# Grouped-attention layers: keys projected in column layout instead of row projection plus transposes, and matmul order in the indexer projection

A Trainium2 kernel in Tile, reviewed for correctness before it was run.

## The reference

~~~python
import math
import jax, jax.numpy as jnp
from jax import lax
import numpy as np
D_MODEL = 2048
BATCH = 1
SEQ = 256
DEPTH = 4
N_MIXERS = 3
EPS = 1e-6
BLOCK = 128
NEG_INF = -1e30
N_BUCKETS = 32
MAX_DISTANCE = 128
N_BIAS_HEADS = 32
MEM_LEN = 256
MEM_HEADS = 4
MEM_HEAD_DIM = 256
MEM_WIDTH = MEM_HEADS * MEM_HEAD_DIM
SELF_WIDTH = D_MODEL
BRANCH_WIDTH = SELF_WIDTH + MEM_WIDTH
A_HEADS = 16
A_Q_LORA = 1536
A_KV_LORA = 512
A_NOPE = 128
A_ROPE = 64
A_V = 128
ROPE_THETA = 10000.0
A_IN = A_Q_LORA + A_KV_LORA + A_ROPE + MEM_WIDTH + BRANCH_WIDTH
B_HEADS = N_BIAS_HEADS
B_KV_HEADS = 4
B_HEAD_DIM = 64
IDX_HEADS = 16
IDX_DIM = 64
IDX_TOPK_MAX = 256
B_IN = (B_HEADS * B_HEAD_DIM + 2 * B_KV_HEADS * B_HEAD_DIM + IDX_HEADS * IDX_DIM
        + IDX_DIM + IDX_HEADS + MEM_WIDTH + BRANCH_WIDTH)
C_HEADS = N_BIAS_HEADS
C_KV_HEADS = 4
C_HEAD_DIM = 64
WINDOW = 128
C_IN = C_HEADS * C_HEAD_DIM + 2 * C_KV_HEADS * C_HEAD_DIM + MEM_WIDTH + BRANCH_WIDTH
N_A = (DEPTH + 2) // 3
N_B = (DEPTH + 1) // 3
N_C = DEPTH // 3
kernel_name = "hybrid_mla_dsa_swa_interleaved"
def _rmsnorm(x, g):
    xf = x.astype(jnp.float32)
    y = xf * lax.rsqrt(jnp.mean(xf * xf, axis=-1, keepdims=True) + EPS)
    return (y * g.astype(jnp.float32)).astype(x.dtype)
def _split(h, sizes):
    offs = [int(v) for v in np.cumsum(sizes)[:-1]]
    return jnp.split(h, offs, axis=-1)
def _rope(x):
    S, d = x.shape[1], x.shape[-1]
    inv = 1.0 / (ROPE_THETA ** (jnp.arange(0, d, 2, dtype=jnp.float32) / d))
    ang = jnp.arange(S, dtype=jnp.float32)[:, None] * inv[None, :]
    if x.ndim == 4:
        ang = ang[:, None, :]
    cos, sin = jnp.cos(ang), jnp.sin(ang)
    xf = x.astype(jnp.float32)
    x1, x2 = xf[..., : d // 2], xf[..., d // 2:]
    return jnp.concatenate([x1 * cos - x2 * sin, x2 * cos + x1 * sin], axis=-1).astype(x.dtype)
def _t5_bucket(rel):
    n = jnp.maximum(rel, 0)
    max_exact = N_BUCKETS // 2
    nf = jnp.maximum(n, 1).astype(jnp.float32)
    large = max_exact + (jnp.log(nf / max_exact) / math.log(MAX_DISTANCE / max_exact)
                         * (N_BUCKETS - max_exact)).astype(jnp.int32)
    large = jnp.minimum(large, N_BUCKETS - 1)
    return jnp.where(n < max_exact, n, large)
def _to_blocks(t):
    B, S = t.shape[0], t.shape[1]
    return t.reshape((B, S // BLOCK, BLOCK) + t.shape[2:]).swapaxes(0, 1)
def _from_blocks(o):
    nb, B = o.shape[0], o.shape[1]
    return o.swapaxes(0, 1).reshape((B, nb * BLOCK) + o.shape[3:])
def _mla_branch(h, w_in, q_norm, w_uq, kv_norm, w_ukv):
    B, S, _ = h.shape
    nb = S // BLOCK
    c_q, c_kv, k_rope, mq, gate = _split(h @ w_in, [A_Q_LORA, A_KV_LORA, A_ROPE, MEM_WIDTH, BRANCH_WIDTH])
    q = (_rmsnorm(c_q, q_norm) @ w_uq).reshape(B, S, A_HEADS, A_NOPE + A_ROPE)
    kv = (_rmsnorm(c_kv, kv_norm) @ w_ukv).reshape(B, S, A_HEADS, A_NOPE + A_V)
    q_nope, q_rope = q[..., :A_NOPE], _rope(q[..., A_NOPE:])
    k_nope, v = kv[..., :A_NOPE], kv[..., A_NOPE:]
    k_rope = _rope(k_rope)
    scale = (A_NOPE + A_ROPE) ** -0.5
    key_idx = jnp.arange(S)
    def block(args):
        qn, qr, start = args
        s = (jnp.einsum('bqhd,bkhd->bhqk', qn, k_nope, preferred_element_type=jnp.float32)
             + jnp.einsum('bqhd,bkd->bhqk', qr, k_rope, preferred_element_type=jnp.float32)) * scale
        causal = (start + jnp.arange(BLOCK))[:, None] >= key_idx[None, :]
        p = jax.nn.softmax(jnp.where(causal, s, NEG_INF), axis=-1)
        return jnp.einsum('bhqk,bkhd->bqhd', p.astype(v.dtype), v)
    o = lax.map(block, (_to_blocks(q_nope), _to_blocks(q_rope), jnp.arange(nb) * BLOCK))
    return _from_blocks(o).reshape(B, S, A_HEADS * A_V), mq, gate
def _dsa_branch(h, w_in, rel_bias):
    B, S, _ = h.shape
    nb = S // BLOCK
    k_top = min(IDX_TOPK_MAX, S // 4)
    G = B_HEADS // B_KV_HEADS
    q, k, v, iq, ik, iw, mq, gate = _split(h @ w_in, [
        B_HEADS * B_HEAD_DIM, B_KV_HEADS * B_HEAD_DIM, B_KV_HEADS * B_HEAD_DIM,
        IDX_HEADS * IDX_DIM, IDX_DIM, IDX_HEADS, MEM_WIDTH, BRANCH_WIDTH])
    q = q.reshape(B, S, B_KV_HEADS, G, B_HEAD_DIM)
    k = k.reshape(B, S, B_KV_HEADS, B_HEAD_DIM)
    v = v.reshape(B, S, B_KV_HEADS, B_HEAD_DIM)
    iq = iq.reshape(B, S, IDX_HEADS, IDX_DIM)
    key_idx = jnp.arange(S)
    gather = jax.vmap(lambda t, i: t[i])
    def block(args):
        qb, iqb, iwb, start = args
        qi = start + jnp.arange(BLOCK)
        dots = jnp.einsum('bqhd,bkd->bqhk', iqb, ik, preferred_element_type=jnp.float32) * IDX_DIM ** -0.5
        score = jnp.einsum('bqhk,bqh->bqk', jax.nn.relu(dots), iwb.astype(jnp.float32)) * IDX_HEADS ** -0.5
        score = jnp.where(qi[:, None] >= key_idx[None, :], score, NEG_INF)
        _, sel = lax.top_k(score, k_top)
        kg = gather(k, sel)
        vg = gather(v, sel)
        rel = qi[None, :, None] - sel
        bias = rel_bias[_t5_bucket(rel)].astype(jnp.float32)
        bias = bias.reshape(B, BLOCK, k_top, B_KV_HEADS, G).transpose(0, 1, 3, 4, 2)
        s = jnp.einsum('bqgjd,bqkgd->bqgjk', qb, kg, preferred_element_type=jnp.float32) * B_HEAD_DIM ** -0.5 + bias
        s = jnp.where((rel >= 0)[:, :, None, None, :], s, NEG_INF)
        p = jax.nn.softmax(s, axis=-1)
        return jnp.einsum('bqgjk,bqkgd->bqgjd', p.astype(vg.dtype), vg)
    o = lax.map(block, (_to_blocks(q), _to_blocks(iq), _to_blocks(iw), jnp.arange(nb) * BLOCK))
    return _from_blocks(o).reshape(B, S, B_HEADS * B_HEAD_DIM), mq, gate
def _swa_branch(h, w_in, sinks, rel_bias):
    B, S, _ = h.shape
    nb = S // BLOCK
    G = C_HEADS // C_KV_HEADS
    q, k, v, mq, gate = _split(h @ w_in, [
        C_HEADS * C_HEAD_DIM, C_KV_HEADS * C_HEAD_DIM, C_KV_HEADS * C_HEAD_DIM, MEM_WIDTH, BRANCH_WIDTH])
    q = q.reshape(B, S, C_KV_HEADS, G, C_HEAD_DIM)
    def band(t):
        tb = t.reshape(B, nb, BLOCK, C_KV_HEADS, C_HEAD_DIM)
        prev = jnp.concatenate([jnp.zeros_like(tb[:, :1]), tb[:, :-1]], axis=1)
        return jnp.concatenate([prev, tb], axis=2).swapaxes(0, 1)
    qi = jnp.arange(BLOCK)
    kj = jnp.arange(2 * BLOCK)
    rel = qi[:, None] + BLOCK - kj[None, :]
    in_window = (rel >= 0) & (rel < WINDOW)
    bias = rel_bias[_t5_bucket(rel)].astype(jnp.float32)
    bias = bias.reshape(BLOCK, 2 * BLOCK, C_KV_HEADS, G).transpose(2, 3, 0, 1)
    sink = sinks.astype(jnp.float32).reshape(C_KV_HEADS, G)[None, :, :, None, None]
    scale = C_HEAD_DIM ** -0.5
    def block(args):
        qb, kb, vb, start = args
        valid = in_window & ((start - BLOCK + kj) >= 0)[None, :]
        s = jnp.einsum('bqgjd,bkgd->bgjqk', qb, kb, preferred_element_type=jnp.float32) * scale + bias
        s = jnp.where(valid, s, NEG_INF)
        m = jnp.maximum(jnp.max(s, axis=-1, keepdims=True), sink)
        e = jnp.exp(s - m)
        p = e / (jnp.sum(e, axis=-1, keepdims=True) + jnp.exp(sink - m))
        return jnp.einsum('bgjqk,bkgd->bqgjd', p.astype(vb.dtype), vb)
    o = lax.map(block, (_to_blocks(q), band(k), band(v), jnp.arange(nb) * BLOCK))
    return _from_blocks(o).reshape(B, S, C_HEADS * C_HEAD_DIM), mq, gate
def _memory_attention(mq, mem_kv):
    B, S, _ = mq.shape
    mk, mv = jnp.split(mem_kv, 2, axis=-1)
    mq = mq.reshape(B, S, MEM_HEADS, MEM_HEAD_DIM)
    mk = mk.reshape(B, -1, MEM_HEADS, MEM_HEAD_DIM)
    mv = mv.reshape(B, -1, MEM_HEADS, MEM_HEAD_DIM)
    s = jnp.einsum('bqhd,bkhd->bhqk', mq, mk, preferred_element_type=jnp.float32) * MEM_HEAD_DIM ** -0.5
    p = jax.nn.softmax(s, axis=-1)
    return jnp.einsum('bhqk,bkhd->bqhd', p.astype(mv.dtype), mv).reshape(B, S, MEM_WIDTH)
def setup_inputs(seed: int = 0) -> dict:
    key = jax.random.key(seed)
    ks = jax.random.split(key, 16)
    nrm = jax.random.normal
    f32 = jnp.float32
    return {
        "x": nrm(ks[0], (BATCH, SEQ, D_MODEL), f32),
        "mem": nrm(ks[1], (BATCH, MEM_LEN, D_MODEL), f32),
        "norm_in": 1.0 + 0.02 * nrm(ks[2], (DEPTH, D_MODEL), f32),
        "final_norm": 1.0 + 0.02 * nrm(ks[3], (D_MODEL,), f32),
        "mem_norm": 1.0 + 0.02 * nrm(ks[4], (D_MODEL,), f32),
        "rel_bias": 0.2 * nrm(ks[5], (N_BUCKETS, N_BIAS_HEADS), f32),
        "w_in_a": nrm(ks[6], (N_A, D_MODEL, A_IN), f32) * D_MODEL ** -0.5,
        "a_q_norm": 1.0 + 0.02 * nrm(ks[7], (N_A, A_Q_LORA), f32),
        "w_uq": nrm(ks[8], (N_A, A_Q_LORA, A_HEADS * (A_NOPE + A_ROPE)), f32) * A_Q_LORA ** -0.5,
        "a_kv_norm": 1.0 + 0.02 * nrm(ks[9], (N_A, A_KV_LORA), f32),
        "w_ukv": nrm(ks[10], (N_A, A_KV_LORA, A_HEADS * (A_NOPE + A_V)), f32) * A_KV_LORA ** -0.5,
        "w_in_b": nrm(ks[11], (N_B, D_MODEL, B_IN), f32) * D_MODEL ** -0.5,
        "w_in_c": nrm(ks[12], (N_C, D_MODEL, C_IN), f32) * D_MODEL ** -0.5,
        "c_sinks": nrm(ks[13], (N_C, C_HEADS), f32),
        "w_mem_kv": nrm(ks[14], (DEPTH, D_MODEL, 2 * MEM_WIDTH), f32) * D_MODEL ** -0.5,
        "w_out": nrm(ks[15], (DEPTH, BRANCH_WIDTH, D_MODEL), f32) * BRANCH_WIDTH ** -0.5,
    }
def reference(x, mem, norm_in, final_norm, mem_norm, rel_bias, w_in_a, a_q_norm, w_uq,
              a_kv_norm, w_ukv, w_in_b, w_in_c, c_sinks, w_mem_kv, w_out):
    mem_n = _rmsnorm(mem, mem_norm)
    for i in range(DEPTH):
        h = _rmsnorm(x, norm_in[i])
        kind, j = i % N_MIXERS, i // N_MIXERS
        if kind == 0:
            self_out, mq, gate = _mla_branch(h, w_in_a[j], a_q_norm[j], w_uq[j], a_kv_norm[j], w_ukv[j])
        elif kind == 1:
            self_out, mq, gate = _dsa_branch(h, w_in_b[j], rel_bias)
        else:
            self_out, mq, gate = _swa_branch(h, w_in_c[j], c_sinks[j], rel_bias)
        mem_out = _memory_attention(mq, mem_n @ w_mem_kv[i])
        y = jnp.concatenate([self_out, mem_out], axis=-1) * jax.nn.silu(gate)
        x = x + y @ w_out[i]
    return _rmsnorm(x, final_norm)
_drawn_inputs = setup_inputs
def setup_inputs(seed=0):
    import zlib
    import numpy as np
    out = dict(_drawn_inputs(seed))
    spreads = {}
    factors = {'norm_in': 3.601,
     'final_norm': 2.943,
     'mem_norm': 8.0,
     'a_q_norm': 8.0,
     'a_kv_norm': 8.0,
     'c_sinks': 5.247}
    for name, (base, spread) in spreads.items():
        noise = np.random.default_rng([zlib.crc32(name.encode()), seed]).standard_normal(out[name].shape)
        drawn = base * np.exp(spread * noise) if base else spread * noise
        out[name] = __import__('jax').numpy.asarray(drawn.astype(out[name].dtype))
    for name, factor in factors.items():
        out[name] = (out[name] * factor).astype(out[name].dtype)
    return out
~~~

## The kernel before

This version passed the check below.

Parts that the change does not touch are left out, as marked.

~~~python
import math
from contextlib import ExitStack
import concourse.bass as bass
import concourse.tile as tile
from concourse import mybir
from concourse._compat import with_exitstack
F32 = mybir.dt.float32
F32R = mybir.dt.float32r
I32 = mybir.dt.int32
AF = mybir.ActivationFunctionType
OP = mybir.AluOpType
AX = mybir.AxisListType
P = 128
S = 256
D = 2048
EPS = 1e-6
NEG = -1e30
TAKEN = -3e38
BIG = 3e38
A_QL, A_KVL, A_ROPE, A_NOPE = 1536, 512, 64, 128
MEMW = 1024
ST = 2
N_TAB = 384
PQ, AUX, WR, PT, WARM = 5, 4, 5, 4, 11
# ... lines 25 to 33 left out
BUCKETS = _buckets()
@with_exitstack
def kernel_body(ctx: ExitStack, tc: tile.TileContext, a: dict, out: bass.AP,
# ... lines 37 to 39 left out
    cst = ctx.enter_context(tc.tile_pool(name="cst", bufs=1))
    wp = ctx.enter_context(tc.tile_pool(name="wp", bufs=1))
    act = ctx.enter_context(tc.tile_pool(name="act", bufs=1))
    wk = ctx.enter_context(tc.tile_pool(name="wk", bufs=1))
    ps = ctx.enter_context(tc.tile_pool(name="ps", bufs=1, space=bass.MemoryType.PSUM))
    dr = ctx.enter_context(tc.tile_pool(name="dr", bufs=1, space=bass.MemoryType.DRAM))
    def misc(name, dt=F32):
        return ps.tile([P, 512], dt, name=name, tag="mp", bufs=4)
    def tmp(name, n=512, dt=F32):
        return wk.tile([P, n], dt, name=name, tag=f"t{n}", bufs=4)
    def small(name, n, dt=F32, bufs=None):
        return wk.tile([P, n], dt, name=name, tag=f"s{n}" if bufs is None else name,
# ... lines 52 to 54 left out
    def part_tile(dt=F32R):
        return wk.tile([P, 512], dt, name="hl", tag="hl", bufs=2)
    def copy_act(o, i, scale=1.0):
        inst = nc.scalar.activation(o, i, AF.Copy, scale=scale)
        if pinned:
            tc.keep_in_program_order(inst)
    pinned = []
    def split(hi, lo, src):
        copy_act(hi, src)
        nc.vector.tensor_sub(lo, src, f32(hi))
    xc = cst.tile([P, 4, 2, 512], F32, name="xc")
# ... lines 66 to 69 left out
    gvec = cst.tile([P, P], F32, name="gvec")
    tc.keep_in_program_order(nc.scalar.dma_start(gvec, a["l_norms"]))
    class Features:
        def __init__(self, src, c):
            self.q = act.tile([P, 4, S], F32, name="ft", tag="pq", bufs=PQ)
# ... lines 75 to 80 left out
    ident = cst.tile([P, P], F32, name="ident")
# ... lines 82 to 84 left out
    identr = cst.tile([P, P], F32R, name="identr")
    ones = cst.tile([P, P], F32, name="ones")
    nc.vector.memset(ones, 1.0)
    onesr = cst.tile([P, P], F32R, name="onesr")
# ... lines 89 to 92 left out
    caus = cst.tile([P, S], F32, name="caus")
    cos = cst.tile([P, 2, A_ROPE], F32, name="cos")
    sin = cst.tile([P, 2, A_ROPE], F32, name="sin")
    nsink = cst.tile([P, 32], F32, name="nsink")
# ... lines 97 to 108 left out
    flat = [dr.tile([32, N_TAB], F32, name=f"flat{v}") for v in range(2)]
    tabs = [[dr.tile([P, 8, N_TAB], F32, name=f"tab{v}{g}") for g in range(4)] for v in range(2)]
    def bias_tables():
        rb = wk.tile([32, 32], F32, name="rb", tag="rb", bufs=1)
        with nc.allow_non_contiguous_dma(reason="4 KB, once"):
            tc.keep_in_program_order(nc.gpsimd.dma_start(rb, a["rel_bias"].rearrange("b h -> h b")))
        tb = [act.tile([P, 2, 4, S], F32, name=f"tb{v}", tag="y", bufs=2)[:32, 0, :2, :].rearrange(
# ... lines 116 to 124 left out
    def table_copies(v, g):
        src = bass.AP(tensor=flat[v].tensor, offset=flat[v].offset + g * 8 * N_TAB,
                      ap=[[0, P], [1, 8 * N_TAB]])
        tc.keep_in_program_order(nc.gpsimd.dma_start(tabs[v][g].rearrange("p h n -> p (h n)"), src))
    def not_before(col):
        tc.keep_in_program_order(nc.gpsimd.tensor_copy(small("tick", 1), col))
    def rsqrt_mean(dst, ssq, n):
# ... lines 132 to 147 left out
    def spread(dst, cols):
# ... lines 149 to 152 left out
        dr_ = tmp("dgr", dt=F32R).rearrange("p (v c) -> p v c", v=2)
        split(dr_[:, 0, :], dr_[:, 1, :], dg)
        for v in range(2):
            nc.tensor.matmul(pr[:, :S], onesr, dr_[:, v, :], start=v == 0, stop=v == 1)
        nc.vector.tensor_copy(dst, pr[:, :S])
    def to_features(dst, t, src, gcol, n=4):
        tp = misc("tp")
        for j in range(n):
            nc.tensor.transpose(tp[:, j * P:(j + 1) * P], src[:, j * P:(j + 1) * P], ident)
        xg = tmp("xg")
        nc.vector.tensor_mul(xg[:, :n * P].rearrange("p (j c) -> p j c", j=n),
                             tp[:, :n * P].rearrange("p (j c) -> p j c", j=n),
                             gvec[:, gcol:gcol + n][:, :, None].to_broadcast([P, n, P]))
        sl = slice(t * P, (t + 1) * P)
        g3 = xg[:, :n * P].rearrange("p (j c) -> p j c", j=n)
        split(dst[:, 0, :n, sl], dst[:, 1, :n, sl], g3)
    def weighted_parts(dst, src, k, gcol):
        g = gvec[:, gcol + k:gcol + k + 1]
        copy_act(dst[:, 0, k, :], src[:, k, :], scale=g)
        nc.vector.scalar_tensor_tensor(dst[:, 1, k, :], src[:, k, :], g, f32(dst)[:, 0, k, :],
                                       op0=OP.mult, op1=OP.subtract)
    def square_sum(col, src):
        junk = tmp("junk")
        return nc.scalar.activation(junk[:, :src.shape[-1]], src, AF.Square, accum_out=col)
    def stage(w, k0, m, cols, each=None):
        n = cols[1] if len(cols) == 2 else cols[1] * cols[4]
        wr = wp.tile([P, ST * 512], F32, name="wr", tag="wr", bufs=WR)
        src = w[k0 * P:(k0 + m) * P, :].rearrange("(k p) n -> p k n", p=P)
        dst = wr[:, :m * n].rearrange("p (k n) -> p k n", k=m)
        if each is not None:
            piece = 1 if k0 < 4 else m
            for k in range(0, m, piece):
                tc.keep_in_program_order(nc.sync.dma_start(dst[:, k:k + piece, :],
                                                           src[:, k:k + piece, cols[0]:cols[0] + n]))
                each(k0 + k + piece - 1)
        elif len(cols) == 2:
            nc.sync.dma_start(dst, src[:, :, cols[0]:cols[0] + n])
        else:
            c0, r, step, off, width = cols
            for k in range(m):
                nc.sync.dma_start(dst[:, k, :].rearrange("p (r c) -> p r c", r=r),
                                  src[:, k, c0:c0 + r * step].rearrange("p (r c) -> p r c", r=r)
                                  [:, :, off:off + width])
        return wr, n
    steps = []
# ... lines 198 to 201 left out
    def parts_of(wr, c0, n):
        wh = wp.tile([P, 512], F32R, name="wh", tag="wh", bufs=3)
        wl = wp.tile([P, 512], F32R, name="wl", tag="wl", bufs=3)
        split(wh[:, :n], wl[:, :n], wr[:, c0:c0 + n])
        return wh, wl
    def rows_by(xt, kts, w, k0, cols, name, prepare=None, each=None, exact_first=False):
        pair = ps.tile([P, 2, 512], F32, name=f"acc_{name}", tag="acc", bufs=2)
        acc = [pair[:, t, :] for t in range(2)]
        for s in range(0, kts, ST):
            m = min(ST, kts - s)
            wr, n = stage(w, k0 + s, m, cols, each)
            other_work()
            for k in range(m):
# ... lines 215 to 219 left out
                if exact_first:
                    seq.sort(key=lambda z: z[2] is wl)
                for n_, (t, v, w_) in enumerate(seq):
                    later = [z for z in seq[n_ + 1:] if z[0] == t]
# ... lines 224 to 227 left out
    def columns_by(xt, kts, w, k0, cols, name):
        pair = ps.tile([P, 2, 2, S], F32, name=f"acc_{name}", tag="acc", bufs=2)
        acc = [pair[:, j] for j in range(2)]
        for s in range(0, kts, 2 * ST):
            m = min(2 * ST, kts - s)
            wr, n = stage(w, k0 + s, m, cols)
            other_work()
            for k2 in range(0, m, 2):
                wh, wl = parts_of(wr, k2 * S, 2 * S)
                for k in range(2):
                    kt = s + k2 + k
                    q = xt[kt // 4]
                    for j in range(2):
                        o = k * S + j * P
                        nc.tensor.matmul(acc[j], wh[:, o:o + P], q[:, :, kt % 4, :],
                                         start=kt == 0, stop=False)
                    for j in range(2):
                        o = k * S + j * P
                        nc.tensor.matmul(acc[j][:, 0, :], wl[:, o:o + P], q[:, 0, kt % 4, :],
                                         start=False, stop=kt == kts - 1)
        return pair
    def columns_of(xt, kts, w, c0, tiles, name):
        pair = ps.tile([P, 2, 512], F32, name=f"acc_{name}", tag="acc", bufs=2)
        acc = [pair[:, 0, :], pair[:, 1, :]] + [misc(f"acc_{name}") for _ in tiles[2:]]
        n = tiles[-1][0] + tiles[-1][1]
        per, each = ST * 512 // n, 512 // n
        for s in range(0, kts, per):
            m = min(per, kts - s)
            wr, _ = stage(w, s, m, (c0, n))
            other_work()
            for k2 in range(0, m, each):
                wh, wl = parts_of(wr, k2 * n, each * n)
                for k in range(each):
                    kt = s + k2 + k
                    q = xt[kt // 4]
                    for (o, width, r0), at in zip(tiles, acc):
                        nc.tensor.matmul(at[:width, :2 * (S - r0)], wh[:, k * n + o:k * n + o + width],
                                         q[:, :, kt % 4, r0:], start=kt == 0, stop=False)
                    for (o, width, r0), at in zip(tiles, acc):
                        nc.tensor.matmul(at[:width, :S - r0], wl[:, k * n + o:k * n + o + width],
                                         q[:, 0, kt % 4, r0:], start=False, stop=kt == kts - 1)
        return pair, acc[2:]
    def total(pair, name="z"):
        z = tmp(name).rearrange("p (j c) -> p j c", j=2)
        copy_act(z, pair[:, :, 1, :])
        nc.vector.tensor_add(z, z, pair[:, :, 0, :])
        return z
    def head_parts(dst, pair):
        copy_act(dst[:, 0], pair[:, :, 0, :])
        z = tmp("zl").rearrange("p (j c) -> p j c", j=2)
        nc.vector.tensor_sub(z, pair[:, :, 0, :], f32(dst)[:, 0])
        nc.vector.tensor_add(dst[:, 1], z, pair[:, :, 1, :])
    class Norm:
        def __init__(self, layer):
            self.layer = layer
            self.ss = small("xss", 8, bufs=2)
            self.at = []
        def chunk(self, c):
            q = act.tile([P, 2, 4, S], F32R, name="xT", tag="xT", bufs=4)
            self.at.append(q)
            for t in range(2):
                src = xc[:, c, t, :]
                to_features(q, t, src, 64 + self.layer * 16 + c * 4)
                square_sum(self.ss[:, t * 4 + c:t * 4 + c + 1], src)
        def first_chunk(self, c):
            ft = Features(a["l_x"], c)
            for h in range(2):
                ft.load(h)
            first_rows(c)
            for _ in range(12):
                yield True
            q = act.tile([P, 2, 4, S], F32R, name="xT", tag="xT", bufs=4)
            self.at.append(q)
            for k in range(4):
                pinned.append(c)
# ... lines 303 to 313 left out
        def finish(self):
            s2 = small("xs2", 2)
            nc.vector.tensor_reduce(s2, self.ss.rearrange("p (t c) -> p t c", t=2), AX.X, OP.add)
            self.rstd = small("xr", 2, bufs=3)
            rsqrt_mean(self.rstd, s2, D)
            self.neg = small("xn", 2, bufs=3)
            nc.vector.tensor_scalar(self.neg, self.rstd, -1.0, None, op0=OP.mult)
            half = small("xh", 2)
            nc.vector.tensor_scalar(half, self.rstd, 0.5, None, op0=OP.mult)
            self.half = wk.tile([P, S], F32, name="half", tag="half", bufs=1)
            spread(self.half, half)
        def col(self, which, t):
            return getattr(self, which)[:, t:t + 1]
    mkT = [[dr.tile([P, 2, 2, S], F32R, name=f"mkT{i}{h}") for h in range(4)] for i in range(depth)]
    mv = [[dr.tile([P, 2, 2, 512], F32R, name=f"mv{i}{p}") for p in range(2)] for i in range(depth)]
    def memory():
        mrstd = cst.tile([P, 2], F32, name="mrstd")
        m16 = cst.tile([P, 2], F32, name="m16")
        mbc = act.tile([P, S], F32, name="mbc", tag="kr", bufs=1)
        mT = [act.tile([P, 2, 4, S], F32R, name="mT", tag=f"big{c}") for c in range(4)]
# ... lines 334 to 345 left out
        def memory_rows(c):
            q = act.tile([P, 2, 512], F32, name="mrow", tag="pq", bufs=PQ)
# ... lines 348 to 351 left out
        def row_scales(mrow):
# ... lines 353 to 357 left out
            rsqrt_mean(mrstd, s2, D)
            nc.vector.tensor_scalar(m16, mrstd, 0.0625, None, op0=OP.mult)
        def values(i, p_, acc):
            v = [act.tile([P, 2, 512], F32R, name="mv", tag="aux", bufs=AUX) for z in range(2)]
            for t in range(2):
                sc = mrstd[:, t:t + 1]
                copy_act(v[0][:, t, :], acc[:, t, :], scale=sc)
                nc.vector.scalar_tensor_tensor(v[1][:, t, :], acc[:, t, :], sc, f32(v[0])[:, t, :],
                                               op0=OP.mult, op1=OP.subtract)
            for z in range(2):
                nc.gpsimd.dma_start(mv[i][p_][:, z], v[z])
        def keys(i, h, acc):
            kT = act.tile([P, 2, 2, S], F32R, name="mkT", tag="pq", bufs=PQ)
            z = total(acc)
            nc.vector.tensor_mul(z, z, mbc[:, None, :].to_broadcast([P, 2, S]))
            split(kT[:, 0], kT[:, 1], z)
            nc.gpsimd.dma_start(mkT[i][h], kT)
        def first_keys(acc):
# ... lines 376 to 379 left out
        for i in range(depth):
            w = a["w_mem_kv"][i]
            for p_ in range(2):
                begins = i == p_ == 0
                if begins:
# ... lines 385 to 388 left out
                    raw = act.tile([P, 2, 512], F32, name="raw", tag="aux", bufs=AUX)
# ... lines 390 to 425 left out
    def gate(nm, w, c0):
        gT = act.tile([P, 4, S], F32, name="gT", tag="gT", bufs=2)
# ... lines 428 to 447 left out
    def spare(i, name, dt=F32):
        return wk.tile([P, 512], dt, name=name, tag=f"spare{i}", bufs=1)
# ... lines 450 to 453 left out
    def masked_softmax(score, bias, scale=None, nsk=None):
        es = []
        mn, sm = small("mn", 2), small("sm", 2)
        for b in range(2):
            n = (b + 1) * P
            sp = score(b)
            u = wk.tile([P, S], F32, name="u", tag="e", bufs=4)
# ... lines 461 to 467 left out
            e = wk.tile([P, S], F32, name="e", tag="e", bufs=4) if nsk is None else u
# ... lines 469 to 491 left out
    def memory_project(nm, i, w, mq0, g0, part, behind):
# ... lines 493 to 495 left out
        v = [act.tile([P, 2, 512], F32R, name="mvr", tag="aux", bufs=AUX) for z in range(2)]
# ... lines 497 to 499 left out
        for h in range(2):
            k = act.tile([P, 2, 2, S], F32R, name="mkr", tag="pq", bufs=PQ)
# ... lines 502 to 504 left out
            q = act.tile([P, 2, 2, S], F32R, name="mqT", tag="pq", bufs=PQ)
# ... lines 506 to 508 left out
    def memory_attend(both, nm, kT, v, qT, gT):
        y = act.tile([P, 2, 4, S], F32R, name="y", tag="y", bufs=2)
        for h in range(2):
            es = []
            mn, sm = small("mn", 2), small("sm", 2)
            for b in range(2):
                sp = misc("msp")
                qs = slice(b * P, (b + 1) * P)
                if both:
# ... lines 518 to 520 left out
                    s = wk.tile([P, S], F32, name="u", tag="e", bufs=4)
# ... lines 522 to 534 left out
                e = wk.tile([P, S], F32, name="e", tag="e", bufs=4)
# ... lines 536 to 543 left out
            pH, pL = (wk.tile([P, 768], F32R, name="pT", tag="pT", bufs=PT)[:, :512] for z in range(2))
# ... lines 545 to 553 left out
        return y
    def rope(dst, src, ts, n):
        m = dst.shape[1]
        q = A_ROPE // 2
# ... lines 558 to 564 left out
    class Latent:
# ... lines 566 to 570 left out
        def first(self):
            nm, w, j = self.nm, self.w, self.j
            self.cT = [act.tile([P, 2, 4, S], F32R, name=f"cT{c}", tag=f"big{c}")
                       for c in range(4)]
            acc1 = rows_by(nm.at, 16, w, 0, (A_QL, 288), "kva", exact_first=True)
            rows_ = act.tile([P, 2, 512], F32, name="ckv", tag="aux", bufs=AUX)
# ... lines 577 to 580 left out
            self.kr = act.tile([P, 2, S], F32R, name="kr", tag="kr", bufs=1)
            for t in range(2):
# ... lines 583 to 586 left out
                kr = wk.tile([P, 1, 1, A_ROPE], F32, name="krr", tag="krr", bufs=1)
# ... lines 588 to 590 left out
                for d in range(2):
                    split(hl[:, 0, d, :], hl[:, 1, d, :], kr[:, 0, :])
                transposed(lambda i0, i1: self.kr[:, i0:i1, t * P:(t + 1) * P],
                           [hl[:, v_].rearrange("p a b -> p (a b)") for v_ in range(2)])
            kvr = small("kvr", 2, bufs=3)
            rsqrt_mean(kvr, ks, A_KVL)
            for t in range(2):
                copy_act(rows_[:, t, :], rows_[:, t, :], scale=kvr[:, t:t + 1])
                to_features(self.cT[3], t, rows_[:, t, :], 56 + j * 4)
            sq = spare(0, "cqs").rearrange("p (j c) -> p j c", j=2)
            for c in range(6):
                acc = columns_by(nm.at, 16, w, 0, (c * 256, 256), "cq")
                z2 = total(acc)
                s1 = sq if c == 0 else tmp("cq1").rearrange("p (j c) -> p j c", j=2)
                nc.scalar.activation(s1, z2, AF.Square)
                if c:
                    nc.vector.tensor_add(sq, sq, s1)
                for m in range(2):
# ... lines 609 to 611 left out
                    hi, lo = (self.cT[n // 4][:, v, n % 4, :] for v in range(2))
                    copy_act(hi, z, scale=gc)
                    nc.vector.scalar_tensor_tensor(lo, z, gc, f32(hi), op0=OP.mult, op1=OP.subtract)
            sq1 = sq[:, 0, :]
            nc.vector.tensor_add(sq1, sq1, sq[:, 1, :])
# ... lines 617 to 619 left out
            s1 = small("cs1", 2)
            nc.vector.tensor_mul(s1, pr[:, :2], nm.rstd)
            s2 = small("cs2", 2)
            nc.vector.tensor_mul(s2, s1, nm.rstd)
            qn = small("qr", 2)
            rsqrt_mean(qn, s2, A_QL)
            qr = small("qx", 2)
            nc.vector.tensor_mul(qr, qn, nm.rstd)
            self.scale = small("qs", 2, bufs=2), small("qsn", 2, bufs=2)
            for z, sg in zip(self.scale, (1.0, -1.0)):
                nc.vector.tensor_scalar(z, qr, sg * (A_NOPE + A_ROPE) ** -0.5, None, op0=OP.mult)
        def last_of_first(self):
            return f32(self.kr)[:, 0, :1]
        def rotary(self, g):
            self.qr = [act.tile([P, 4, S], F32R, name="qrT", tag="aux", bufs=AUX) for z in range(2)]
            acc = rows_by(self.cT[:3], 12, a["w_uq"][self.j], 0, (g * 768, 8, 192, A_NOPE, A_ROPE), "qr")
            for z in range(2):
                rows_ = tmp("qrr").rearrange("p (t h d) -> p t h d", t=2, h=4)
                rope(rows_, acc[:, :, z * S:(z + 1) * S].rearrange("p t (h d) -> p t h d", h=4), slice(0, 2), 4)
                rows_ = rows_.rearrange("p t h d -> p t (h d)")
                four_heads(self.qr[z], [rows_[:, t] for t in range(2)])
        def project(self, g):
# ... lines 642 to 644 left out
            v = act.tile([P, 2, 512], F32R, name="va", tag="aux", bufs=AUX)
            vf = spare(g % 2, "vf")
            def keys(half):
                acc = columns_by(self.cT[3:], 4, wkv, 0, (g * 1024 + half * 512, 2, 256, 0, A_NOPE), "kn")
                kn.append(act.tile([P, 2, 2, S], F32R, name="kn", tag="pq", bufs=PQ))
                head_parts(kn[half], acc)
            def queries(half):
                acc = columns_by(self.cT[:3], 12, wq, 0, (g * 768 + half * 384, 2, 192, 0, A_NOPE), "qn")
                qn.append(act.tile([P, 2, 2, S], F32R, name="qn", tag="pq", bufs=PQ))
                head_parts(qn[half], acc)
            keys(0)
            queries(0)
            acc = rows_by(self.cT[3:], 4, wkv, 0, (g * 1024, 4, 256, A_NOPE, A_NOPE), "va")
            copy_act(vf, acc[:, 1, :])
            split(v[:, 0, :], v[:, 1, :], acc[:, 0, :])
            keys(1)
            queries(1)
            if g % 2 == 0:
                self.rotary(g)
            return qn, self.qr[g % 2], kn, (v[:, 0], v[:, 1], vf), gate(self.nm, self.w, self.g0 + g * 512)
        def attend(self, qn, qr, kn, v, gT):
            y = act.tile([P, 2, 4, S], F32R, name="y", tag="y", bufs=2)
            for h in range(4):
                def score(b):
                    sp = misc("sp")
                    qs = slice(b * P, (b + 1) * P)
                    q, k, z = qn[h // 2], kn[h // 2], h % 2
                    if b == 0:
                        seq = [(q[:, 0, z, qs], k[:, :, z, :P]), (q[:, 1, z, qs], k[:, :, z, :P]),
                               (qr[:, h, qs], self.kr[:, :, :P])]
                    else:
                        seq = [(q[:, 0, z, qs], k[:, :, z, :]), (q[:, 1, z, qs], k[:, 0, z, :]),
                               (qr[:, h, qs], self.kr)]
                    for n_, (l, r_) in enumerate(seq):
                        n = r_.shape[-1] * (r_.shape[1] if len(r_.shape) == 3 else 1)
                        nc.tensor.matmul(sp[:, :n], l, r_, start=n_ == 0, stop=n_ == 2)
                    return sp
                tp = masked_softmax(score, lambda b, n: caus[:, S - n:], self.scale)
                pT = wk.tile([P, 768], F32R, name="pT", tag="pT", bufs=PT)
                pT = pT[:, :S], pT[:, S:2 * S], tmp("pf")[:, :P]
                split(pT[0], pT[1], tp[:, :S])
                copy_act(pT[2], tp[:, S:S + P])
                if h % 2 == 0:
                    o = misc("o")
                attend(o[:, (h % 2) * S:(h % 2 + 1) * S],
                       [z[:, h * P:(h + 1) * P] for z in v], pT)
                if h % 2 == 1:
                    gated(y, o, gT, h - 1)
            return y
    class Grouped:
        def __init__(self, nm, i, sparse):
            self.nm, self.i, self.sparse = nm, i, sparse
            self.w = a["w_in_b"][0] if sparse else a["w_in_c"][0]
            self.kv0 = 2048
            self.mq0 = 2560 + (1104 if sparse else 0)
            self.g0 = self.mq0 + MEMW
        def first(self):
            nm, w = self.nm, self.w
            acc = rows_by(nm.at, 16, w, 0, (self.kv0, 512), "kv")
            self.k = act.tile([P, 4, 2, S], F32R, name="kd", tag="big0")
            vs = act.tile([P, 4, S], F32, name="vs", tag="aux", bufs=AUX)
            self.v, self.sel = vs[:, :2, :], vs[:, 2:, :]
            ks = tmp("ks").rearrange("p (t c) -> p t c", t=2)
            for t in range(2):
                sc = nm.col("rstd", t)
                copy_act(ks[:, t, :], acc[:, t, :S], scale=sc)
                copy_act(self.v[:, t, :], acc[:, t, S:], scale=sc)
            for t in range(2):
                self.dup(lambda i0, i1: self.k.rearrange("p g v s -> p (g v) s")
                         [:, i0:i1, t * P:(t + 1) * P], ks[:, t, :], 4)
            if self.sparse:
                steps.append(self.select())
            else:
                self.spaced_values()
        def last_of_first(self):
            return self.iw[:, 16:17] if self.sparse else f32(self.k[:, 0])[:, 0, :1]
        def spaced_values(self):
            self.vz = [act.tile([P, 2, 9 * 64], F32R, name="vz", tag=f"big{1 + z}") for z in range(2)]
            for z in range(2):
                nc.gpsimd.memset(f32(self.vz[z]), 0.0)
            for t in range(2):
                hi, lo = (self.vz[z][:, t, 64:].rearrange("p (g c) -> p g c", c=P)[:, :, :64] for z in range(2))
                split(hi, lo, self.v[:, t, :].rearrange("p (g c) -> p g c", c=64))
        def dup(self, dst, src, n):
            s3 = src.rearrange("p (g d) -> p g d", g=n)
            for g0 in range(0, n, 2):
                m = min(2, n - g0)
                hl = part_tile()[:].rearrange("p (g v e d) -> p g v e d", g=2, v=2, e=2)
                for d in range(2):
                    split(hl[:, :m, 0, d, :], hl[:, :m, 1, d, :], s3[:, g0:g0 + m])
                transposed(lambda i0, i1: dst(2 * g0 + i0, 2 * g0 + i1),
                           [hl[:, g, v].rearrange("p a b -> p (a b)")
                            for g in range(m) for v in range(2)])
        def select(self):
            nm, w = self.nm, self.w
            iqT = [act.tile([P, 16, (64, P)[b]], F32R, name=f"iqT{b}", tag=f"big{2 - b}") for b in range(2)]
            ikd = act.tile([P, 2, S], F32R, name="ikd", tag="kr", bufs=1)
            iw = self.iw = small("iw", 32, bufs=2)
            for h0 in range(0, 16, 4):
                tiles = [(0, P, 64), (P, P, 64)] + ([(S, 80, 0)] if h0 == 12 else [])
                acc, more = columns_of(nm.at, 16, w, 2560 + h0 * 64, tiles, "iq")
                z = tmp("zi")[:, :384].rearrange("p (j c) -> p j c", j=2)
                copy_act(z, acc[:, :, 192:384])
                nc.vector.tensor_add(z, z, acc[:, :, :192])
                for h, main, low in ((0, slice(0, 64), slice(64, P)), (1, slice(64, P), slice(0, 64))):
                    for b, rows in ((0, slice(0, 64)), (1, slice(64, 192))):
                        dst = iqT[b][:, h0 + h:h0 + 4:2, :]
                        copy_act(dst[main], z[main, :, rows])
                        nc.vector.tensor_sub(dst[low], z[main, :, rows], f32(dst)[main])
            self.indexer_keys(ikd, iw, more[0])
            iw2 = small("iw2", 8, bufs=2)
            pairs = iw[64:, :16].rearrange("p (h e) -> p h e", e=2)
            for e in range(2):
                nc.scalar.activation(iw2[64 * e:64 * e + 64], pairs[:, :, e], AF.Copy)
            return self.selection(iqT, ikd, iw, iw2)
        def indexer_keys(self, ikd, iw, acc):
            nm = self.nm
            z = tmp("z")[:, :S]
            copy_act(z[:80], acc[:80, S:])
            nc.vector.tensor_add(z[:80], z[:80], acc[:80, :S])
            tp = misc("tp")
            for t in range(2):
                nc.tensor.transpose(tp[:, t * P:t * P + 80], z[:80, t * P:(t + 1) * P], ident[:80, :80])
            for t in range(2):
                copy_act(iw[:, t * 16:(t + 1) * 16], tp[:, t * P + 64:t * P + 80], scale=nm.col("rstd", t))
                nc.vector.tensor_scalar(iw[:, t * 16:(t + 1) * 16], iw[:, t * 16:(t + 1) * 16],
                                        nm.col("rstd", t), 0.25, op0=OP.mult, op1=OP.mult)
            zs = tmp("zs")[:, :S]
            nc.vector.scalar_tensor_tensor(zs[:64], z[:64], 2.0, nm.half[:64], op0=OP.mult, op1=OP.mult)
            for rows in (slice(0, 64), slice(64, P)):
                copy_act(ikd[rows, 0, :], zs[:64])
                nc.vector.tensor_sub(ikd[rows, 1, :], zs[:64], f32(ikd)[:64, 0, :])
        def selection(self, iqT, ikd, iw, iw2):
            nc.gpsimd.memset(self.sel[:64, 0, :P], 0.0)
            for b in range(2):
                n = (b + 1) * P
                rows = slice(0, P) if b else slice(64, P)
                both = spare(0, "sco")
                sco = [both[:, z * S:(z + 1) * S] for z in range(2)]
                cur = 0
                for h in range((8, 16)[b]):
                    sp = misc("isp")
                    rl = wk.tile([P, S], F32, name="rl", tag="e", bufs=4)
                    if b == 0:
                        nc.tensor.matmul(sp[:, :S], iqT[0][:, 2 * h:2 * h + 2, :].rearrange("p h c -> p (h c)"),
                                         ikd[:, :, :P], start=True, stop=True)
                        lo = tmp("isl")[:, :S]
                        copy_act(lo[:, :P], sp[:, P:S])
                        nc.vector.tensor_add(lo[:, :P], lo[:, :P], sp[:, :P])
                        nc.scalar.activation(rl[:, :n], lo[:, :P], AF.Relu, scale=0.125)
                        c = iw2[:, h:h + 1]
                    else:
                        for v in range(2):
                            nc.tensor.matmul(sp[:, :S], iqT[1][:, h, :], ikd[:, v, :],
                                             start=v == 0, stop=v == 1)
                        nc.scalar.activation(rl[:, :n], sp[:, :n], AF.Relu, scale=0.125)
                        c = iw[:, 16 + h:17 + h]
                    if h == 0:
                        nc.vector.tensor_scalar(sco[0][:, :n], rl[:, :n], c, None, op0=OP.mult)
                    else:
                        nc.vector.scalar_tensor_tensor(sco[1 - cur][:, :n], rl[:, :n], c,
                                                       sco[cur][:, :n], op0=OP.mult, op1=OP.add)
                        cur = 1 - cur
                    yield True
                if b == 0:
                    even = tmp("isl")[:, :S]
                    nc.scalar.activation(even[64:, :n], sco[cur][:64, :n], AF.Copy)
                    nc.vector.tensor_add(sco[cur][64:, :n], sco[cur][64:, :n], even[64:, :n])
                nc.vector.tensor_add(sco[1 - cur][rows, :n], sco[cur][rows, :n], caus[rows, S - n:])
                cur = 1 - cur
                for it in range(8):
                    m8 = small("m8", 8)
                    nc.vector.max(m8[rows], sco[cur][rows, :n])
                    nc.vector.match_replace(sco[1 - cur][rows, :n], m8[rows], sco[cur][rows, :n], TAKEN)
                    cur = 1 - cur
                    yield True
                nc.vector.tensor_scalar(self.sel[rows, b, :n], sco[cur][rows, :n], -2e38, NEG,
                                        op0=OP.is_gt, op1=OP.mult)
            self.spaced_values()
        def heads_by_columns(self, dst, acc):
            zs = part_tile(F32)[:].rearrange("p (j c) -> p j c", j=2)
            copy_act(zs, acc[:, :, 1, :])
            nc.vector.tensor_add(zs, zs, acc[:, :, 0, :])
            eighth = self.nm.half[:, None, :].to_broadcast([P, 2, S])
            nc.vector.scalar_tensor_tensor(zs, zs, 0.25, eighth, op0=OP.mult, op1=OP.mult)
            for h, main, low in ((0, slice(0, 64), slice(64, P)), (1, slice(64, P), slice(0, 64))):
                copy_act(dst[main, h::2, :], zs[main])
                nc.vector.tensor_sub(dst[low, h::2, :], zs[main], f32(dst)[main, h::2, :])
        def project(self, g):
            nm = self.nm
            q = [act.tile([P, 4, S], F32R, name="qS", tag="pq", bufs=PQ) for z in range(2)]
            for z in range(2):
                acc = columns_by(nm.at, 16, self.w, 0, (g * 512 + z * S, S), "q")
                self.heads_by_columns(q[z], acc)
            bm = act.tile([P, 8, S], F32, name="bm", tag="big3")
            tab = tabs[0 if self.sparse else 1][g]
            nc.gpsimd.dma_start(bm, bass.AP(tensor=tab.tensor, offset=tab.offset + 127,
                                            ap=[[8 * N_TAB - 1, P], [N_TAB, 8], [1, S]]))
            return g, q, bm, gate(nm, self.w, self.g0 + g * 512)
        def attend(self, g, q, bm, gT):
            while steps:
                other_work()
            y = act.tile([P, 2, 4, S], F32R, name="y", tag="y", bufs=2)
            for h in (0, 2, 1, 3, 4, 6, 5, 7):
# ... lines 849 to 858 left out
                def bias(b, n):
# ... lines 860 to 862 left out
                    bs = wk.tile([P, S], F32, name="bs", tag="e", bufs=4)
# ... lines 864 to 868 left out
                if half == 0:
                    pHL = [wk.tile([P, 3, 2, P], F32R, name="pT2", tag="pT", bufs=PT) for z in range(2)]
# ... lines 871 to 890 left out
    def last_out(w, part, y):
        fg = act.tile([P, D], F32, name="fg", tag="big2")
        fn = a["final_norm"]
        nc.gpsimd.dma_start(fg, bass.AP(tensor=fn.tensor, offset=fn.offset, ap=[[0, P], [1, D]]))
        xg = [act.tile([P, D], F32, name="xg", tag=f"big{t}") for t in range(2)]
        f4 = small("fs4", 10, bufs=1)
        ov = out.rearrange("b (t p) d -> t p (b d)", p=P)
        def add(c0, n, t, acc, col):
            xs = x_part(t, c0, n)
            inst = nc.vector.tensor_add(xs, xs, acc)
# ... lines 901 to 914 left out
        def shares(ss):
# ... lines 916 to 918 left out
            return e, h
        def rsqrt_of(col, e, h):
            q = small("fq", 1)
            pin(nc.scalar.activation(q, col, AF.Sqrt, bias=e, scale=1.0 / D))
# ... lines 923 to 944 left out
        for m in range(4):
            q = act.tile([P, 2, 4, S], F32R, name="wk", tag="xT", bufs=4)[:].rearrange("p a b c -> p (a b c)") \
# ... lines 947 to 954 left out
        pairs = [ps.tile([P, 2, 512], F32, name="acc_wo2", tag="acc", bufs=2) for c in range(2)]
# ... lines 956 to 986 left out
    split_w = [dr.tile([P, 4, 2, S], F32R, name=f"sw{m}") for m in range(4)]
# ... lines 988 to 1065 left out
_INS = ["x", "mem", "final_norm", "rel_bias", "w_in_a", "w_uq",
        "w_ukv", "w_in_b", "w_in_c", "c_sinks", "w_mem_kv", "w_out"]
def kernel(**inputs):
# ... lines 1069 to 1076 left out
    for name, v in ([(n, inputs[n]) for n in _INS] + list(_laid_out(inputs).items())
# ... lines 1078 to 1080 left out
        args[name] = nc.dram_tensor(f"in_{name}_dram", v.shape, _mybir.dt.from_np(v.dtype),
                                    kind="ExternalInput").ap()
    out = nc.dram_tensor("out_0_dram", (1, S, D), _mybir.dt.float32, kind="ExternalOutput").ap()
# ... lines 1084 to 1088 left out
~~~

## The change

The key heads of the two grouped-attention layers are now produced already transposed by `columns_by`, scaled per token with `nm.half`, and written as high and low parts into both partition halves of `self.k`. This removes the row-to-column duplication helper `dup` and its PE transposes, and leaves `rows_by` only the 256 value columns. In `columns_of`, the high-weight and low-weight matmuls of a tile now follow each other directly.

~~~diff
--- before.py
+++ after.py
@@ -262,9 +262,8 @@
                     q = xt[kt // 4]
                     for (o, width, r0), at in zip(tiles, acc):
                         nc.tensor.matmul(at[:width, :2 * (S - r0)], wh[:, k * n + o:k * n + o + width],
                                          q[:, :, kt % 4, r0:], start=kt == 0, stop=False)
-                    for (o, width, r0), at in zip(tiles, acc):
                         nc.tensor.matmul(at[:width, :S - r0], wl[:, k * n + o:k * n + o + width],
                                          q[:, 0, kt % 4, r0:], start=False, stop=kt == kts - 1)
         return pair, acc[2:]
     def total(pair, name="z"):
@@ -699,20 +698,23 @@
             self.mq0 = 2560 + (1104 if sparse else 0)
             self.g0 = self.mq0 + MEMW
         def first(self):
             nm, w = self.nm, self.w
-            acc = rows_by(nm.at, 16, w, 0, (self.kv0, 512), "kv")
+            acck = columns_by(nm.at, 16, w, 0, (self.kv0, S), "kd")
+            z = total(acck, "ks")
+            acc = rows_by(nm.at, 16, w, 0, (self.kv0 + S, S), "kv")
             self.k = act.tile([P, 4, 2, S], F32R, name="kd", tag="big0")
             vs = act.tile([P, 4, S], F32, name="vs", tag="aux", bufs=AUX)
             self.v, self.sel = vs[:, :2, :], vs[:, 2:, :]
-            ks = tmp("ks").rearrange("p (t c) -> p t c", t=2)
-            for t in range(2):
-                sc = nm.col("rstd", t)
-                copy_act(ks[:, t, :], acc[:, t, :S], scale=sc)
-                copy_act(self.v[:, t, :], acc[:, t, S:], scale=sc)
-            for t in range(2):
-                self.dup(lambda i0, i1: self.k.rearrange("p g v s -> p (g v) s")
-                         [:, i0:i1, t * P:(t + 1) * P], ks[:, t, :], 4)
+            nc.vector.scalar_tensor_tensor(z, z, 2.0, nm.half[:, None, :].to_broadcast([P, 2, S]),
+                                           op0=OP.mult, op1=OP.mult)
+            for e in range(2):
+                head = slice(64 * e, 64 * e + 64)
+                for rows in (slice(0, 64), slice(64, P)):
+                    copy_act(self.k[rows, e::2, 0, :], z[head])
+                    nc.vector.tensor_sub(self.k[rows, e::2, 1, :], z[head], f32(self.k)[head, e::2, 0, :])
+            for t in range(2):
+                copy_act(self.v[:, t, :], acc[:, t, :S], scale=nm.col("rstd", t))
             if self.sparse:
                 steps.append(self.select())
             else:
                 self.spaced_values()
@@ -724,18 +726,8 @@
                 nc.gpsimd.memset(f32(self.vz[z]), 0.0)
             for t in range(2):
                 hi, lo = (self.vz[z][:, t, 64:].rearrange("p (g c) -> p g c", c=P)[:, :, :64] for z in range(2))
                 split(hi, lo, self.v[:, t, :].rearrange("p (g c) -> p g c", c=64))
-        def dup(self, dst, src, n):
-            s3 = src.rearrange("p (g d) -> p g d", g=n)
-            for g0 in range(0, n, 2):
-                m = min(2, n - g0)
-                hl = part_tile()[:].rearrange("p (g v e d) -> p g v e d", g=2, v=2, e=2)
-                for d in range(2):
-                    split(hl[:, :m, 0, d, :], hl[:, :m, 1, d, :], s3[:, g0:g0 + m])
-                transposed(lambda i0, i1: dst(2 * g0 + i0, 2 * g0 + i1),
-                           [hl[:, g, v].rearrange("p a b -> p (a b)")
-                            for g in range(m) for v in range(2)])
         def select(self):
             nm, w = self.nm, self.w
             iqT = [act.tile([P, 16, (64, P)[b]], F32R, name=f"iqT{b}", tag=f"big{2 - b}") for b in range(2)]
             ikd = act.tile([P, 2, S], F32R, name="ikd", tag="kr", bufs=1)
~~~

## The check

The check is the build for the chip, then a run in the instruction-level simulator with its race detector on. The run must end, and the outputs must be finite and agree with the reference within bounds. The ways it can end:

A. it passes
B. a data race: two accesses to the same memory (SBUF, PSUM or DRAM) that nothing orders, a PSUM bank conflict among them
C. a semaphore race: a wait that different increments can meet, or an increment or clear that is not ordered with a wait and can change what the wait sees
D. deadlock or hang: instructions wait on each other for ever, whether the build finds the cycle, the simulator stops, or the run times out
E. NaN or inf turns up in an output or on the way
F. wrong values: finite, but they differ from the reference by more than the check allows
G. a read of memory that was never written or still holds another tile's data, or an access out of bounds
H. the build refuses the kernel: no space, an operand or instruction that the hardware rules do not allow, or a check of the builder such as low-precision accumulation
I. the chip stops the program with an error

## The review, before the run

**`columns_of`.** Each accumulator keeps its order: the `wh` matmul, then the `wl` matmul, for each `kt`. The targets `pair[:, 0, :]`, `pair[:, 1, :]` and the `misc` tile are 512 fp32 each, one bank apiece. No group's start therefore clears another's bits. `start=kt == 0` and the final `stop` are unchanged. Safe.

**Projection shapes.** `columns_by(..., (self.kv0, S), "kd")` stages 4 × 256 = 1024 floats, exactly `ST * 512`. The value call takes columns `kv0 + 256` to `kv0 + 511`. `rows_by` already runs with a width other than 512 (288 for "kva"). Safe.

**PSUM slots.** `acck` and `acc` each take one of the two "acc" slots. `total` drains `acck` without depending on the second projection. Safe.

**`z` held across `rows_by`.** It takes one of four `t512` slots. Its scaling needs only `nm.half`, and the writes into `self.k` need only the release of `big0` by earlier work. No cycle is visible. A remaining unknown is the hidden schedule that fills `nm.at`.

**Scale.** `half` is 0.5·rstd along tokens on every partition, so 2.0·half is rstd. `indexer_keys` uses the same idiom. Safe.

**Layout.** Column 128j + p of the key block is head g = 2j + e with e = p // 64. `z[head]` is therefore [64, 2, S], matching `self.k[rows, e::2, v, :]`. Head mapping is right.

**Operand partitions.** Both SBUF inputs of the `tensor_sub` start at `64 * e`, in the same quadrant. Safe.

**Order of writes and reads inside `self.k`.** This place deserves the least trust. The low part is computed as `z[head] - f32(self.k)[head, e::2, 0, :]`, so the rounded high part is read back from partitions `head`. The inner loop always runs `slice(0, 64)` and then `slice(64, P)`:

- e=0, rows 0–63: the copy writes k[0:64, 0::2, 0], and the subtraction reads k[0:64, 0::2, 0]. It is written.
- e=0, rows 64–127: the copy writes k[64:128, 0::2, 0], and the subtraction reads k[0:64, 0::2, 0]. It is written.
- e=1, rows 0–63: the copy writes k[0:64, 1::2, 0], but the subtraction reads k[64:128, 1::2, 0]. Nothing has written that region; the e=0 trips touched only heads 0 and 2.
- e=1, rows 64–127: only now does the copy write k[64:128, 1::2, 0].

The third trip reads heads 1 and 3 on partitions 64–127 one trip too early. The tracker follows program order, so it cannot move the later copy ahead. It orders that copy after the read as a write-after-read.

The pattern works in `indexer_keys` because its read-back is always `[:64]`, which the first trip writes. It works in `heads_by_columns` because the read-back uses `main`, the rows just copied. Here the read-back rows follow `e`, while the write order does not.

**What the read finds.** `self.k` uses tag "big0", which earlier held `mT` and, in layer 0, `cT[0]`. Each is 2048 fp32 per partition, the same extent as `self.k`. The bytes therefore still belong to an earlier tile, not to fresh memory. The simulator refuses such a read at the first sparse layer, before values can be compared. Without that guard, the low parts of heads 1 and 3 on rows 0–63 would be z minus an old tile's contents, and those scores would be wrong.

The cure is to read back `f32(self.k)[rows, ...]` only if the input quadrants still agree, or to visit `rows == head` first.

**Chances.** A 4%, B 1%, C 0%, D 2%, E 2%, F 4%, G 84%, H 3%, I 0%.

Forecast: G

## The result

The version read memory that it had not written, or went out of bounds.

~~~text
RuntimeError: Attempt to read data for sbuf tensor kd_10762 (id: 2306) accessed memory that's potentially conflicting with
  - cT0_3739 (line 572, id: 783)
~~~

## The repair

A later version passed the same check. Against the failing version:

~~~diff
--- before.py
+++ after.py
@@ -703,19 +703,19 @@
             z = total(acck, "ks")
             acc = rows_by(nm.at, 16, w, 0, (self.kv0 + S, S), "kv")
             self.k = act.tile([P, 4, 2, S], F32R, name="kd", tag="big0")
             vs = act.tile([P, 4, S], F32, name="vs", tag="aux", bufs=AUX)
             self.v, self.sel = vs[:, :2, :], vs[:, 2:, :]
             nc.vector.scalar_tensor_tensor(z, z, 2.0, nm.half[:, None, :].to_broadcast([P, 2, S]),
                                            op0=OP.mult, op1=OP.mult)
             for e in range(2):
                 head = slice(64 * e, 64 * e + 64)
-                for rows in (slice(0, 64), slice(64, P)):
+                for rows in (head, slice(64 - 64 * e, P - 64 * e)):
                     copy_act(self.k[rows, e::2, 0, :], z[head])
                     nc.vector.tensor_sub(self.k[rows, e::2, 1, :], z[head], f32(self.k)[head, e::2, 0, :])
             for t in range(2):
                 copy_act(self.v[:, t, :], acc[:, t, :S], scale=nm.col("rstd", t))
             if self.sparse:
                 steps.append(self.select())
             else:
                 self.spaced_values()
         def last_of_first(self):
~~~

## Why

**The fault.** The new key path in `Grouped.first` writes the high part of a key into one partition half, then reads a high part back to form the low part:

`copy_act(self.k[rows, e::2, 0, :], z[head])`
`nc.vector.tensor_sub(self.k[rows, e::2, 1, :], z[head], f32(self.k)[head, e::2, 0, :])`

The copy writes partitions `rows`, but the read-back takes partitions `head`. The read-back is therefore sound only if the copy with `rows` equal to `head` has already run. The failing loop fixes the order for both values of `e`: `for rows in (slice(0, 64), slice(64, P)):`.

- `e = 0`: `head` is 0–63 and the first trip writes those rows. Both subtractions read written bytes.
- `e = 1`, first trip: `rows` is 0–63 and `head` is 64–127. The copy writes `self.k[0:64, 1::2, 0, :]`. The subtraction reads `self.k[64:128, 1::2, 0, :]`, which only the next trip writes.

The `e = 0` trips do not help, because `0::2` covers heads 0 and 2 and the read is of heads 1 and 3. In code order the read comes before its only producer, so dependency tracking sees a write after a read and keeps it that way.

**The message.** `self.k` is allocated with `name="kd", tag="big0"`. The latent layer allocates `cT0` under the same tag in the same `bufs=1` pool. Both tiles hold 2048 fp32 per partition, so every byte of `kd` that is still unwritten lies over `cT0`. The simulator refused the read of `kd` and named `cT0` as the other party.

The reported line 572 fits the `self.cT` allocation, which is line 573 before the change moved it up by one. Only layer 0 allocates a `cT0` ahead of a grouped layer. In layer 2 the previous `big0` tile among the printed lines would be layer 1's own `kd`. The stop is therefore most likely in layer 1.

In elements per partition, heads 1 and 3 of the high part occupy 512–767 and 1536–1791. In `cT0`, laid out as `[P, 2, 4, S]`, those are the high and low parts of its third k-tile.

**The repair.** One line changes, to `for rows in (head, slice(64 - 64 * e, P - 64 * e)):`. For `e = 0` the order stays 0–63, then 64–127. For `e = 1` it becomes 64–127, then 0–63. The first trip now always writes the rows that both subtractions read.

This is a cure and does not merely silence the check. Both trips round the same `z[head]`, so the high part on `head` is the right one to subtract for either half. The four trips together still fill both halves for all four heads. The two SBUF inputs of the subtraction still start on the same partition.

**What has no part in it.** The matmul order in `columns_of`, the split into `columns_by` and `rows_by`, the scaling by `nm.half`, the value copies and the removal of `dup` are all identical in the version that passed.

**Not settled.** The message names neither the instruction, the partitions nor the layer. Those come from reading the code, supported by the one-line repair. No run shows how far the output would have been off had the read been allowed.

## On a chip

By the code it would do harm: the read would take old data (`cT0` in layer 1; by the printed lines, layer 1's `kd` in layer 2), so the low parts of key heads 1 and 3 on partitions 0–63 would be `z` minus unrelated numbers, and scores built from them would be wrong. Nothing shown describes a chip check on which tile owns the bytes, so silently wrong values are the likely form; no chip run is shown.

## The review in hindsight

The review was right in both letter and cause. The deciding step was to write out all four `(e, rows)` trips and ask, for each, which earlier copy had written `k[head, e::2, 0]`. The third trip had no answer. Comparing with `indexer_keys` and `heads_by_columns`, which also read a high part back, showed why the same idiom is safe there and not here. It then followed tag "big0" back to `cT[0]`, the tile the tool named.

One flaw is real, in the suggested cures. Reading back `f32(self.k)[rows, ...]` was offered "only if the input quadrants still agree". On the two cross trips `rows` and `head` start at partitions 0 and 64, so they never agree. The Trainium skill page "VectorE: DVE Perf Modes" says the compiler back end refuses some two-input vector instructions, `tensor_tensor` among them, when the start partitions of their SBUF inputs differ. The other suggestion, visiting `rows == head` first, avoids this, and that is the repair.

## What to carry to other kernels

When a high/low split writes one region and reads the high part back from another, list every trip and name the earlier write that covers each read. A loop order that suits the first value of an outer index can be wrong for the second. When an idiom is carried over from code where the read-back region was fixed or was the one just written, check that the property still holds once the region depends on the loop index. A tile on a shared tag can have an earlier tile's data beneath its unwritten parts, so a read that comes too early can find old numbers.
